# A change to a kernel

A Trainium2 kernel in raw Bass. Each change is traced through the code before it is run; then its result is given, and at the end why.

## The inputs

From the reference program:

~~~python
D_MODEL = 2048
BATCH = 1
SEQ = 256
DEPTH = 2
GRID_W = 64
CTX_LEN = 256
D_MIX = D_MODEL
SGU_WIDTH = D_MIX // 2
SGU_GROUPS = 8
SGU_GROUP_DIM = SGU_WIDTH // SGU_GROUPS
CHUNK = 128
ATTN_WIDTH = D_MIX - SGU_WIDTH
HEAD_DIM = 128
N_Q_HEADS = ATTN_WIDTH // HEAD_DIM
N_KV_HEADS = 2
KV_WIDTH = N_KV_HEADS * HEAD_DIM
Q_BLOCK = 128
ROPE_THETA = 10000.0
EPS = 1e-6
SPLIT_POINTS = (
    SGU_WIDTH,
    2 * SGU_WIDTH,
    3 * SGU_WIDTH,
    3 * SGU_WIDTH + ATTN_WIDTH,
    3 * SGU_WIDTH + ATTN_WIDTH + KV_WIDTH,
    3 * SGU_WIDTH + ATTN_WIDTH + 2 * KV_WIDTH,
)
KV_START = SPLIT_POINTS[3]
KV_END = SPLIT_POINTS[5]
D_IN = SPLIT_POINTS[5] + ATTN_WIDTH
DEPTH_2 = 4
N_MIXERS = 4
N_SSD = (DEPTH_2 + 3) // 4
N_FOX = (DEPTH_2 + 2) // 4
N_MLA = (DEPTH_2 + 1) // 4
N_S5 = DEPTH_2 // 4
ALPHA = (2.0 * DEPTH_2) ** 0.25
BETA = (8.0 * DEPTH_2) ** -0.25
LN_EPS = 1e-5
RMS_EPS = 1e-6
SSD_EXPAND = 2
SSD_D_INNER = SSD_EXPAND * D_MODEL
SSD_HEADDIM = 64
SSD_GROUPS = 8
def setup_inputs(seed=0):
    out = dict(first_inputs(seed))
    for name, value in second_inputs(seed + 1).items():
        if name != "x":
            out[name + "_2"] = value
    return out
def setup_inputs(seed=0):
    import zlib
    import numpy as np
    out = dict(_drawn_inputs(seed))
    spreads = {}
    factors = {'ctx': 5.32,
     'norm_w': 8.0,
     'b_mod': 6.511,
     'b_sgu': 8.0,
     'v_norm_w': 8.0,
     'q_norm_w': 8.0,
     'k_norm_w': 8.0,
     'ssd_conv_b_2': 200.0,
     'ssd_d_2': 200.0,
     'ssd_norm_w_2': 64.0,
     'mla_q_norm_2': 8.0,
     'mla_kv_norm_2': 8.0,
     's5_lambda_re_2': 64.0,
     's5_lambda_im_2': 64.0,
     's5_log_step_2': 64.0,
     's5_b_re_2': 64.0,
     's5_b_im_2': 64.0,
     's5_c_re_2': 64.0,
     's5_c_im_2': 64.0,
     's5_d_2': 8.0,
     's5_w_glu_2': 3.788,
     's5_b_glu_2': 64.0,
     'ssd_a_log_2': 2.813}
    for name, (base, spread) in spreads.items():
        noise = np.random.default_rng([zlib.crc32(name.encode()), seed]).standard_normal(out[name].shape)
        drawn = base * np.exp(spread * noise) if base else spread * noise
        out[name] = jnp.asarray(drawn.astype(out[name].dtype))
    for name, factor in factors.items():
        out[name] = (out[name] * factor).astype(out[name].dtype)
    return out
~~~

## The kernel

This version passes the check below. Parts that the changes do not touch are left out, as marked.

~~~python
import math
from contextlib import ExitStack
from dataclasses import dataclass, field
from typing import Any, Callable
import numpy as np
import concourse.bass as bass
from concourse import mybir
F32 = mybir.dt.float32
F32R = mybir.dt.float32r
I32 = mybir.dt.int32
ACT = mybir.ActivationFunctionType
ALU = mybir.AluOpType
AX_X = mybir.AxisListType.X
P = 128
D = 2048
KT = D // P
T = 256
# ... lines 18 to 21 left out
CHUNK = 128
# ... lines 23 to 30 left out
UNIT = UNIT_TILES * P
RING = 4
HIGH, LOW, BOTH = 0, 1, slice(0, 2)
# ... lines 34 to 39 stand in the diff
TURN = 6.2831845
# ... lines 41 to 43 left out
PARAMS = dict(
# ... lines 45 to 47 left out
    f_bias=1, mla_q_norm=4, mla_kv_norm=4, s5_d=KT, b_glu=KT,
# ... lines 49 to 55 left out
    at, out = 0, {}
# ... lines 57 to 63 left out
    def __init__(self, sem, count=0):
        self.sem, self.count = sem, count
    def take(self, n):
        share = Share(self.sem, self.count)
        self.count += n
        return share
class Share:
    def __init__(self, sem, base):
        self.sem, self.base = sem, base
    def at(self, n):
        return self.base + n
class Order:
    def __init__(self, eng, sem):
        self.eng, self.sem, self.n = eng, sem, 0
    def step(self):
        self.n = self.n + 1
        return self.n
# ... lines 81 to 96 left out
    at, out = 0, {}
# ... lines 98 to 110 left out
LAYER_ORDER = [(name, i) for name in "kv" for i in range(N_KV)] \
# ... lines 112 to 139 left out
FOX_ORDER = fox_order()
SSD_FIRST = dict(z=0, x=SSD_Z, b=2 * SSD_Z, c=2 * SSD_Z + SSD_GROUPS, dt=SSD_Z + SSD_XBC)
SSD_ORDER = ssd_order()
# ... lines 143 to 149 stand in the diff
    return out + [("z", h) for h in range(12, MLA_HEADS)]
# ... lines 151 to 155 left out
MLA_ORDER = mla_order()
S5_ORDER = s5_order()
# ... lines 158 to 162 left out
def mla_units(first):
    out = []
    for name, h in MLA_ORDER:
        section, block = MLA_PLACE[name][0], MLA_PLACE[name][1] + h
        if section == "mla_in":
            out += [first[section] + 2 * block, first[section] + 2 * block + 1]
# ... lines 169 to 176 stand in the diff
            for section, block in (LAYER_PLACE[kind],)]
# ... lines 178 to 180 left out
    for name, k, n in stream_plan():
        if name.startswith(("mod", "attn_in")) or name in ("mla_q_up", "mla_kv_up"):
            continue
        if name.startswith("gate_in"):
            units = []
# ... lines 186 to 192 left out
        if name in ("out0", "out1"):
            out += [("split", first[name] + 2 * b + i) for b in range(n) for i in (1, 0)]
# ... lines 195 to 206 stand in the diff
            out += [("split", u) for pair in by_halves(units, SSD_OUT_LEAD) for u in pair]
# ... lines 208 to 213 left out
def landings():
    count, out = [0] * RING, []
    for kind, _ in SEQUENCE:
# ... lines 217 to 223 left out
class Block:
# ... lines 225 to 236 left out
    both: Any = None
    before: Any = None
# ... lines 239 to 244 stand in the diff
class Part:
    block: Block
    end: int
    first: int = 0
def halves_first(blocks, n):
    return [Part(block, block.kt // 2) for block in blocks[:n]] + blocks
def quarters_first(blocks, n):
    return [Part(block, block.kt // 4 * (q + 1)) for q in range(3) for block in blocks[:n]] + blocks
def build(nc, ins, out):
    with ExitStack() as ctx:
        cursor = [(nc.sbuf_base + 63) // 32 * 32]
        end = nc.sbuf_usable_end
        def place(name, shape, offset, dt=F32):
# ... lines 258 to 268 left out
        norm_root = keep("norm_root", [P, T])
        w_lo = place("w_lo", [P, RING, UNIT], cursor[0], F32R)
        raw = keep("raw", [P, RING, UNIT])
        w_hi = keep("w_hi", [P, RING, UNIT], F32R)
        xT = keep("xT", [P, KT, T])
# ... lines 274 to 277 left out
        def at_work(name, shape, kb, dt=F32):
            return place(name, shape, work_at + int(kb * KB), dt)
# ... lines 280 to 284 left out
        def param(name, a=0, b=None):
            lo, hi = PARAM_AT[name]
            return params[:, lo + a:(hi if b is None else lo + b)]
# ... lines 288 to 295 left out
        multiplied = sem("multiplied")
        halves_added = sem("halves_added")
        taken = {"act": sem("taken_by_scalar"), "dve": sem("taken_by_vector")}
# ... lines 299 to 302 left out
        order = {"scalar": Order(nc.scalar, sem("scalar_order")), "vector": Order(nc.vector, sem("vector_order")),
                 "gpsimd": Order(nc.gpsimd, sem("gpsimd_order"))}
# ... lines 305 to 313 left out
        def signal(name, n):
            if name not in signals:
                signals[name] = Signal(sem(name))
            return signals[name].take(n)
# ... lines 318 to 322 left out
        block = ctx.enter_context(nc.Block())
# ... lines 324 to 354 left out
        def split_hi(act, until):
            while split_at["act"] < min(until, N_SPLIT):
                n = split_at["act"]
                act.wait_ge(landed[n % RING], LANDED[n])
                act.activation(w_hi[:, n % RING, :], raw[:, n % RING, :], ACT.Copy).then_inc(hi_ready, 1)
                split_at["act"] = n + 1
        def split_lo(dve, until):
            while split_at["dve"] < min(until, N_SPLIT):
                n = split_at["dve"]
                dve.wait_ge(hi_ready, n + 1)
                dve.tensor_tensor(w_lo[:, n % RING, :], raw[:, n % RING, :], w_hi[:, n % RING, :].bitcast(F32),
                                  ALU.subtract).then_inc(lo_ready, 1)
                split_at["dve"] = n + 1
        def flow(blocks, banks=4, late=0, tensor_side=None, scalar_early=None, vector_side=None,
# ... lines 369 to 388 left out
            for j, block in enumerate(b for b in blocks if isinstance(b, Block)):
                place = j % banks if block.place is None else block.place
                block.bank, block.both = psum[place][:, 0:block.width], psum[place].rearrange("p (v t) -> p v t", v=2)
                block.before = in_bank.get(place)
                in_bank[place] = block
            assert tile % UNIT_TILES == 0
# ... lines 395 to 400 stand in the diff
                first, at = [piece for piece in block.pieces if piece[0] <= kk][-1]
                return divmod(at + kk - first, UNIT_TILES)
            def multiply(pe, block, tiles, g):
                if block.before and tiles[0] == 0:
                    pe.wait_ge(taken[block.before.taker], block.before.count)
# ... lines 406 to 450 left out
            def add_halves(dve, block, end):
                dve.wait_ge(multiplied, end)
                if block.previous:
# ... lines 454 to 463 stand in the diff
# ... lines 464 to 470 left out
                    if taken_by(g, "act"):
                        if blocks[g].wide:
                            act.wait_ge(halves_added, blocks[g].added)
                        else:
                            act.wait_ge(multiplied, ends[g] + 1)
                        blocks[g].take(act, norm_root[:, :] if blocks[g].wide else blocks[g].bank).then_inc(taken["act"], 1)
# ... lines 477 to 482 stand in the diff
# ... lines 483 to 505 left out
        def act_rhs(width_of_block, offset=0, first=0):
            def rhs(k, part, w):
                a = (first + k) * width_of_block + offset
                return act_parts[:, part, a:a + w]
            return rhs
# ... lines 511 to 572 left out
        def mod_add(dve, layer, p, panel, bank=5, conditions=2):
# ... lines 574 to 673 left out
        def mod_col(layer, b, v):
# ... lines 675 to 681 stand in the diff
                pass
# ... lines 683 to 690 left out
            def begin_scalar(self, act, split):
                pass
            def begin_vector(self, dve, split):
                pass
# ... lines 695 to 737 left out
        def tile_of(a, first, k, width, offset):
# ... lines 739 to 761 stand in the diff
                if not half:
# ... lines 763 to 796 left out
            def scalar(self, act, r):
                if r == 10:
                    act.wait_ge(self.half_summed.sem, self.half_summed.at(1))
                    act.activation(self.half[:, :], self.sums[0], ACT.Copy, scale=2.0).then_inc(self.half_ready.sem, 1)
                if r - 1 in self.at:
# ... lines 802 to 807 stand in the diff
                dve.tensor_tensor(self.d[:, a:end, :], xT[:, a:end, :],
                                  self.half[:, :].unsqueeze(1).broadcast_to([P, end - a, T]), ALU.subtract) \
                   .then_inc(self.centred.sem, end - a)
# ... lines 811 to 828 stand in the diff
                   .then_inc(self.shifted.sem, 1)
            def scale(self, dve, p):
# ... lines 831 to 834 left out
# ... lines 835 to 840 stand in the diff
                dve.wait_ge(ordered.sem, ordered.step())
                dve.tensor_tensor(self.off[:, :], self.mean[:, :], self.half[:, :], ALU.subtract).then_inc(ordered.sem, 1)
                dve.wait_ge(ordered.sem, ordered.step())
                dve.tensor_tensor(self.off[:, :], self.off[:, :], self.off[:, :], ALU.mult).then_inc(ordered.sem, 1)
                dve.wait_ge(ordered.sem, ordered.step())
                dve.wait_ge(self.vars.sem, self.vars.at(1))
# ... lines 847 to 856 stand in the diff
                    if p + 2 < pieces:
# ... lines 858 to 866 stand in the diff
            def __init__(self):
                self.affine([(tmp0_both[:, :, k, :], [(mod_col(0, KT + k, v), mod_col(0, k, v), ("act", "dve")[v])
                                                      for v in range(2)], pair_of(act_hi, 0, 2 * k), pair_of(act_lo, 0, 2 * k))
                             for k in range(KT)])
            opened = 3 * QUARTERED
# ... lines 872 to 1021 left out
            def __init__(self):
                self.high, self.low = signal("tiles_high", KT), signal("tiles_low", KT)
# ... lines 1024 to 1038 left out
            def begin_scalar(self, act, split):
                self.split_high(act, KT - 1)
            def begin_vector(self, dve, split):
                self.split_low(dve, KT - 1)
# ... lines 1043 to 1062 left out
        def layer_flow(layer, before, behind):
# ... lines 1064 to 1091 left out
            H, G = N_Q, SGU_GROUPS
# ... lines 1093 to 1425 left out
                def take(act, ps):
                    if j:
                        act.wait_ge(k_stats.sem, k_stats.at(j))
                    act.activation(sq[:, :], ps, ACT.Square)
                    return act.activation(k[:, j, :], ps, ACT.Copy)
                return take
            def take_v(j):
                def take(act, ps):
                    if j:
                        act.wait_ge(v_turned.sem, v_turned.at(j))
                    return act.activation(v_raw[:, :], ps, ACT.Copy)
                return take
            def take_q(h):
                def take(act, ps):
                    if h == 0:
                        act.wait_ge(k_stats.sem, k_stats.at(N_KV))
                    else:
                        act.wait_ge(q_stats.sem, q_stats.at(h))
                    if h >= 2:
                        act.wait_ge(scored.sem, scored.at(h - 1))
                    act.activation(sq[:, 0:width], ps, ACT.Square)
                    return act.activation(q[:, h % 2, :], ps, ACT.Copy, scale=param("q_norm_w", layer, layer + 1))
                return take
            def take_vg(i):
                def take(act, ps):
                    act.wait_ge(*((s_turned.sem, s_turned.at(i)) if i else (v_turned.sem, v_turned.at(N_KV))))
                    return act.activation(vg[:, :], ps, ACT.Gelu_apprx_tanh)
                return take
            def take_za(i):
                def take(act, ps):
                    if i >= 2:
                        act.wait_ge(s_gated.sem, s_gated.at(i - 1))
                    return act.activation(za[i % 2][:, :], ps, ACT.Silu)
# ... lines 1459 to 1686 left out
        def ssd():
            H, G, HG = SSD_HEADS, SSD_GROUPS, SSD_HEADS // SSD_GROUPS
# ... lines 1689 to 1955 left out
                def take(act, ps):
                    i = conv_at[block]
                    if i >= 2:
                        act.wait_ge(convolved.sem, convolved.at(i - 1))
                    b = channel(block)
                    act.activation(conv_acc[i % 2][:, :], ps, ACT.Identity, scale=conv_col(block, 3),
                                   bias=param("conv_b", b, b + 1))
                    return act.activation(conv_x[i % 2][:, :], ps, ACT.Copy)
                return take
            def take_z(k):
                def take(act, ps):
                    if k // 4 in (2, 3):
                        act.wait_ge(low.sem, low.at(k // 4 - 1))
                    return act.activation(z_place(k // 4)[:, k % 4, :], ps, ACT.Silu)
                return take
# ... lines 1971 to 1975 left out
            def wait_result(pe, kk):
                if kk % 4 == 0:
                    pe.wait_ge(low.sem, low.at(kk // 4 + 1))
            blocks = []
            for kind, n in SSD_ORDER:
                take = take_dt if kind == "dt" else take_z(n) if kind == "z" else take_conv((kind, n))
                blocks.append(Block(KT, T, act_rhs(T), take, wait=None if blocks else tokens_in.wait_tile,
# ... lines 1983 to 1989 stand in the diff
# ... lines 1990 to 2003 left out
        norms = []
        ssd()
        class CausalHeads:
# ... lines 2007 to 2109 left out
            def output_blocks(self):
                def wait_tile(pe, kk):
                    pe.wait_ge(self.low_ready.sem, self.low_ready.at(kk + 1))
                return [Block(KT, T, act_rhs(T, first=KT), lambda dve, ps, b=b: add_scaled(dve, ps, b), "dve",
                              None if b else wait_tile, wide=b < KT - 1) for b in range(KT)]
        def keys(tile):
            return slice(0, P) if tile == 0 else slice(P, P + T)
        def fox():
            H = FOX_HEADS
            y = at_work("fox_y", [P, KT, T], 0)
            key_cum = at_work("fox_key_cum", [P, H, T], 16)
            q, k, v = (at_work(f"fox_{n}", [P, 2, T], 32 + 2 * i) for i, n in enumerate("qkv"))
            x, e, t, cum, low = (at_work(f"f_{n}", [P, T], 38 + i) for i, n in enumerate(("x", "e", "t", "cum", "min")))
            query_cum = at_work("fox_query_cum", [P, 2, H], 43)
            probs = [at_work(f"fox_p_{s}", [P, T + P], 44 + 1.5 * s) for s in range(2)]
            probs_t = [at_work(f"fox_pt_{s}", [P, T + P], 47 + 1.5 * s) for s in range(2)]
            v_t = [at_work(f"fox_vt_{s}", [P, T], 50 + s) for s in range(2)]
# ... lines 2127 to 2134 stand in the diff
            query_ready = signal("fox_query_ready", 1)
# ... lines 2136 to 2142 left out
            heads = CausalHeads("fox", H, slots, n_in, lambda h: blocks[at["z", h]].count, y, probs, probs_t,
# ... lines 2144 to 2164 left out
                    score(pe, h)
# ... lines 2166 to 2172 stand in the diff
                if g == lead + 7:
                    act.wait_ge(turned.sem, turned.at(1))
                    act.activation(query_cum[:, :, :], psum[7][:, 0:2 * H].rearrange("p (c h) -> p c h", c=2),
                                   ACT.Copy).then_inc(query_ready.sem, 1)
# ... lines 2177 to 2230 left out
            def gpsimd_side(pool):
                pool.wait_ge(cum_ready.sem, cum_ready.at(1))
                pool.dma_start(cum_rows[0].rearrange("(h t) -> h t", t=T), cum[r, :]).then_inc(cum_written.sem, 16)
                pool.wait_ge(cum_written.sem, cum_written.at(16))
# ... lines 2235 to 2242 stand in the diff
                        act.wait_ge(v_turned.sem, v_turned.at(h - 1))
                    return act.activation(part[:, h % 2, :], ps, ACT.Copy)
# ... lines 2245 to 2257 stand in the diff
        def mla():
            H, PAIR = MLA_HEADS, 2
            y = at_work("mla_y", [P, KT, T], 0)
            lat = at_work("mla_lat", [P, 8, T], 16)
# ... lines 2262 to 2264 left out
            q_pe, k_pe = at_work("mla_q_pe", [P, 8, T], 48), at_work("mla_k_pe", [P, T], 56)
# ... lines 2266 to 2269 left out
            probs = [at_work(f"mla_p_{s}", [P, T + P], 73 + 1.5 * s) for s in range(2)]
# ... lines 2271 to 2280 stand in the diff
# ... lines 2281 to 2299 left out
            def norm_stats(pe, n):
                pe.wait_ge(squared.sem, squared.at(n + 1))
                for b in range(4):
                    last = pe.matmul(psum[3][:, 0:T], const("over_512"), sq[n][:, b, :], start=(b == 0), stop=(b == 3))
                last.then_inc(stats.sem, 1)
# ... lines 2305 to 2312 left out
            def score(pe, h):
# ... lines 2314 to 2319 left out
                for tile in range(2):
                    cols, nk = slice(tile * P, tile * P + P), P + tile * P
                    pe.matmul(bank[:, keys(tile)], q[:, j, cols], k[:, j, 0:nk], start=True, stop=False)
                    last = pe.matmul(bank[:, keys(tile)], q_pe[rows, h // 2, cols], k_pe[rows, 0:nk],
# ... lines 2324 to 2331 stand in the diff
                if g in spins:
                    spin_multiply(pe, spins[g])
            def norm_squares(act, n):
                act.wait_ge(taken["act"], blocks[at["lat", 4 * n + 3]].count)
                act.activation(sq[n][:, :, :], lat[:, 4 * n:4 * n + 4, :], ACT.Square).then_inc(squared.sem, 1)
# ... lines 2337 to 2341 left out
            def norm_high(act, n):
                act.wait_ge(scaled.sem, scaled.at(n + 1))
                for b in range(4):
# ... lines 2345 to 2351 stand in the diff
                    act.activation(tmp[:, :], ang[:, :], ACT.Abs).then_inc(ordered.sem, 1)
                    act.wait_ge(ordered.sem, ordered.step())
# ... lines 2354 to 2364 stand in the diff
                ordered = order["vector"]
                dve.wait_ge(pos_landed.sem, pos_landed.at(16))
                dve.tensor_copy(ang[:, :], pos[:, :]).then_inc(ordered.sem, 1)
# ... lines 2368 to 2411 left out
            def soften(dve, h):
# ... lines 2413 to 2421 left out
# ... lines 2422 to 2433 stand in the diff
                for h in heads.heads_at("gate", g):
# ... lines 2435 to 2467 left out
                def take(act, ps):
                    if h >= 4:
                        act.wait_ge(scored.sem, scored.at(h - 3))
                    return act.activation(dst[:, h // 2 % 2 * 2 + h % 2, :], ps, ACT.Copy)
                return take
            def take_values(h):
                def take(act, ps):
                    if h >= 4:
                        act.wait_ge(heads.mixed.sem, heads.mixed.at(h - 2))
                    return act.activation(v_t[:, h // 2 % 2, :, :, :].rearrange("p c h d -> p (c h d)"), ps, ACT.Copy)
# ... lines 2478 to 2488 stand in the diff
                    blocks.append(Block(KT, T, act_rhs(T), take_z(h)))
                elif name == "q_pe":
                    blocks.append(Block(4, T, latent(0), take_into(q_pe[:, h, :]), wait=wait_latent(0)))
                elif name == "v":
                    blocks.append(Block(8, TT, None, take_values(h), products=multiply_values))
# ... lines 2494 to 2501 stand in the diff
        def s5():
# ... lines 2503 to 2515 left out
# ... lines 2516 to 2523 stand in the diff
# ... lines 2524 to 2761 left out
            def take_z(k):
                return lambda act, ps: act.activation(z[:, k, :], ps, ACT.Silu)
            def take_glu(b):
                return lambda act, ps: act.activation(glu[:, b, :], ps, ACT.Sigmoid, bias=param("b_glu", b, b + 1))
            def wait_y(b):
                def wait(pe, kk):
# ... lines 2768 to 2770 left out
                        pe.wait_ge(y_low.sem, y_low.at(kk + 1))
# ... lines 2772 to 2785 stand in the diff
        stage(tensor=norms[3].begin_tensor, scalar=lambda act: norms[3].begin_scalar(act, lambda i: None),
              vector=lambda dve: norms[3].begin_vector(dve, lambda i: None))
        @block.sync
        def _(sp):
# ... lines 2790 to 2854 left out
    parts = dict(
        ident=np.eye(P), ones=np.ones((P, P)), over_d=np.full((P, P), 1.0 / D),
        over_512=np.full((P, P), 1.0 / 512), over_128=np.full((P, P), 1.0 / P), rotate=rotate,
        causal=np.concatenate([np.zeros((P, P)), diagonal], 1),
        keep=np.concatenate([upto, np.ones((P, P)), upto], 1),
        cos=np.cos(angle), sin=np.sin(angle), inv_freq=inv_freq[:, None], eps_rms=col(EPS_RMS),
# ... lines 2861 to 2866 left out
    pair = lambda v: np.repeat(v[:, :, None], 2, axis=2).reshape(P, -1)
    s5 = lambda v: np.ascontiguousarray(v.reshape(S5_STATE_TILES, P).T)
    parts = dict(
        cond=np.stack([fm(a["c"][0]), fm(a["c_ctx"])], 2).reshape(P, -1),
        norm_w=np.concatenate([fm(a["norm_w"][i]) for i in range(DEPTH)], 1),
        b_mod=np.concatenate([pair(fm(a["b_mod"][i])) for i in range(DEPTH)], 1),
        v_norm_w=np.concatenate([fm(a["v_norm_w"][i]) for i in range(DEPTH)], 1),
        q_norm_w=fm(a["q_norm_w"]), k_norm_w=fm(a["k_norm_w"]),
        ln_g=fm(a["ln_g_2"]), ln_b=fm(a["ln_b_2"]),
# ... lines 2876 to 2878 left out
        f_bias=padded(a["fox_f_bias_2"][0]),
# ... lines 2880 to 2894 left out
    mla_in = a["mla_w_in_2"][0]
    q_up = a["mla_w_q_up_2"][0].reshape(512, MLA_HEADS, 192)
    kv_up = a["mla_w_kv_up_2"][0].reshape(512, MLA_HEADS, 256)
    k_pe = mla_in[:, 1024:1088]
# ... lines 2899 to 2909 left out
    for part in ("re", "im"):
# ... lines 2911 to 2932 left out
~~~

## The check

Each version is built for the chip and then run in the instruction-level simulator with its race detector on. The run must end, and the outputs must be finite and agree with the reference within bounds. A version can fail by a data race, a semaphore race, a deadlock, NaN or inf, wrong values, a read of memory that it has not written, or a refusal by the build. The simulator fills memory that was never written with NaN and refuses most reads of bytes that still belong to an earlier tile.

## Change 1, to the kernel above

~~~diff
--- before.py
+++ after.py
@@ -34,6 +34,7 @@
 AHEAD = 2
 QUARTERED = 4
 LEAD = dict(gate_in1=2, fox_in=3, mla_in=3, s5_in=2, s5_glu=4)
+OPEN = dict(fox_in=4, mla_in=4, s5_in=3)
 SSD_OUT_LEAD = 3
 EARLY_RING = 8
 LATE_RING = 4
@@ -143,7 +144,7 @@
 BLOCK_ORDER = {"fox_in": [FOX_FIRST[name] + h for name, h in FOX_ORDER],
                "ssd_in": [SSD_FIRST[name] + k for name, k in SSD_ORDER]}
 def mla_order():
-    out = [("lat", i) for i in range(8)] + [("k_pe", 0)] + [("z", h) for h in range(4)]
+    out = [("z", h) for h in range(4)] + [("lat", i) for i in range(8)] + [("k_pe", 0)]
     out += [("q_pe", i) for i in range(8)]
     for h in range(0, MLA_HEADS, 2):
         out += [("q", h), ("q", h + 1), ("k", h), ("k", h + 1), ("v", h), ("z", 4 + h // 2)]
@@ -169,8 +170,10 @@
         elif block % 2 == 0:
             out.append(first[section] + block // 2)
     return out
-def by_halves(units, n):
-    return [pair[i] for i in range(2) for pair in units[:n]] + [u for pair in units[n:] for u in pair]
+def by_halves(units, n, whole=0):
+    rest = units[whole:]
+    return [u for pair in units[:whole] for u in pair] + [pair[i] for i in range(2) for pair in rest[:n]] \
+        + [u for pair in rest[n:] for u in pair]
 def sequence():
     first, out = first_units(), []
     lead = [first[section + "0"] + 2 * (block + i) for kind, i in LAYER_ORDER[:QUARTERED]
@@ -195,12 +198,13 @@
             continue
         if name == "mla_in":
             units = mla_units(first)
-            lead = [units[2 * i:2 * i + 2] for i in range(LEAD[name])]
-            out += [("split", u) for u in by_halves(lead, LEAD[name]) + units[2 * LEAD[name]:]]
+            n = OPEN[name] + LEAD[name]
+            lead = [units[2 * i:2 * i + 2] for i in range(n)]
+            out += [("split", u) for u in by_halves(lead, LEAD[name], OPEN[name]) + units[2 * n:]]
             continue
         if name in LEAD:
             units = [[first[name] + 2 * b, first[name] + 2 * b + 1] for b in BLOCK_ORDER[name]]
-            out += [("split", u) for u in by_halves(units, LEAD[name])]
+            out += [("split", u) for u in by_halves(units, LEAD[name], OPEN.get(name, 0))]
             continue
         if name == "ssd_out":
             units = [[[first[name] + 4 * b + 2 * half + i for i in range(2)] for half in range(2)] for b in range(n)]
@@ -239,6 +243,7 @@
     count: int = 0
     shape: Any = None
     wide: bool = False
+    bias: Any = None
     added: int = 0
     previous: Any = None
 @dataclass
@@ -395,6 +400,10 @@
             unit_at[0] = tile // UNIT_TILES
             slots = len(blocks)
             opened = before.opened if before else 0
+            n_raw = before.n_raw if before else 0
+            if n_raw:
+                before.raw_blocks = blocks[:n_raw]
+                before.raw_ends = [n + 1 for n in ends[:n_raw]]
             if behind:
                 behind.attach(out_at, [b for b in blocks[out_at:] if b])
             def tile_at(block, kk):
@@ -454,10 +463,12 @@
                     dve.wait_ge(taken["act"], block.previous.count)
                 dve.reduce_sum(norm_root[:, :], block.both.rearrange("p v t -> p t v"), AX_X).then_inc(halves_added, 1)
             def taken_by(g, taker):
-                return isinstance(blocks[g], Block) and blocks[g].taker == taker
+                return g >= n_raw and isinstance(blocks[g], Block) and blocks[g].taker == taker
             def scalar(act):
                 if opened:
                     before.open_scalar(act, lambda n: split_hi(act, n0 + n))
+                elif n_raw:
+                    before.begin_scalar(act, lambda n: split_hi(act, n0 + n))
                 elif before:
                     before.begin_scalar(act, lambda i: split_hi(act, n0 + AHEAD + (i >= 3) + (i >= 5)))
                 for g in range(opened, slots):
@@ -477,6 +488,8 @@
             def vector(dve):
                 if opened:
                     before.open_vector(dve, lambda n: split_lo(dve, n0 + n))
+                elif n_raw:
+                    before.begin_vector(dve, lambda n: split_lo(dve, n0 + n))
                 elif before:
                     before.begin_vector(dve, lambda i: split_lo(dve, n0 + AHEAD + (i >= 5) + (i >= 7)))
                 for g in range(opened, slots):
@@ -675,7 +688,7 @@
             a = layer * 96 + b * 2 + v
             return modulation[:, a:a + 1]
         class Hand:
-            first_slot, counts, opened = 0, (), 0
+            first_slot, counts, opened, n_raw = 0, (), 0, 0
             def attach(self, first_slot, blocks):
                 self.first_slot, self.counts = first_slot, [block.count for block in blocks]
             def tensor(self, pe, r):
@@ -739,23 +752,80 @@
             at = (first + k) * width + offset
             return a[:, at:at + T]
         class LayerNorm(Affine):
-            def __init__(self, n, mean_bank, var_bank, out=True):
+            def __init__(self, n, mean_bank, var_bank, n_raw=0):
+                self.n, self.n_raw = n, n_raw
                 self.sums, self.var = [psum[mean_bank][:, i * T:i * T + T] for i in range(2)], psum[var_bank][:, 0:T]
                 self.d = at_work(f"ln_d{n}", [P, KT, T], 0)
-                self.half, self.mean, self.off = (at_work(f"ln_{name}{n}", [P, T], 48 + i)
+                self.half, self.mean, self.off = (at_work(f"ln_{name}{n}", [P, T], 49 + i)
                                                   for i, name in enumerate(("half", "mean", "off")))
-                self.acc = [at_work(f"ln_acc{n}_{i}", [P, T], 51 + i) for i in range(2)]
+                self.acc = [at_work(f"ln_acc{n}_{i}", [P, T], 52 + i) for i in range(2)]
+                self.shifts = at_work(f"ln_shifts{n}", [P, 8], 54)
+                if n_raw:
+                    self.raw = at_work(f"ln_raw{n}", [P, 2, KT, T + 2], 16, F32R)
+                    self.raw_high, self.raw_low = signal("tiles_whole", KT + 1), signal("tiles_whole_too", KT + 1)
                 self.added, self.squares_added = signal("ln_added", 13), signal("ln_squares_added", 3)
                 self.half_summed, self.half_ready = signal("ln_half_summed", 1), signal("ln_half_ready", 1)
                 self.centred, self.squared = signal("ln_centred", KT), signal("tiles_squared", KT)
                 self.means, self.vars, self.spread = signal("ln_means", 1), signal("tiles_summed", 1), signal("ln_spread", 1)
+                self.raw_scaled = signal("ln_spread", n_raw)
                 self.rooted = signal("tiles_rooted", 1)
                 self.shifted, self.scaled = signal("ln_shifted", KT // 2), signal("tiles_scaled", KT // 2)
                 self.at = {10: (0, 4), 11: (4, 8), 12: (8, 12), 13: (12, 13), 14: (13, 14), 15: (14, 15)}
                 self.affine([(xT[:, k:k + 2, :], [(param("ln_g", n * KT + i, n * KT + i + 1),
                                                    param("ln_b", n * KT + i, n * KT + i + 1), "act") for i in (k, k + 1)],
                               pair_of(act_hi, 0, k), pair_of(act_lo, 0, k)) for k in range(0, KT, 2)])
-                self.out = out
+                self.out = n_raw > 0
+            def weight(self, k):
+                return param("ln_g", self.n * KT + k, self.n * KT + k + 1)
+            def raw_columns_high(self, act):
+                act.wait_ge(taken["dve"], self.counts[0])
+                for i, name in enumerate(("ln_g", "ln_b")):
+                    one = act.activation(self.raw[:, 0, :, T + i], param(name, self.n * KT, self.n * KT + KT), ACT.Copy)
+                one.then_inc(self.raw_high.sem, 1)
+            def raw_columns_low(self, dve):
+                dve.wait_ge(self.raw_high.sem, self.raw_high.at(1))
+                for i, name in enumerate(("ln_g", "ln_b")):
+                    one = dve.tensor_tensor(self.raw[:, 1, :, T + i], param(name, self.n * KT, self.n * KT + KT),
+                                            self.raw[:, 0, :, T + i].bitcast(F32), ALU.subtract)
+                one.then_inc(self.raw_low.sem, 1)
+            def raw_split_high(self, act, k):
+                act.wait_ge(taken["dve"], self.counts[k])
+                act.activation(self.raw[:, 0, k, 0:T], xT[:, k, :], ACT.Copy, scale=self.weight(k)) \
+                   .then_inc(self.raw_high.sem, 1)
+            def raw_split_low(self, dve, k):
+                dve.wait_ge(self.raw_high.sem, self.raw_high.at(k + 2))
+                dve.scalar_tensor_tensor(out=self.raw[:, 1, k, 0:T], in0=xT[:, k, :], scalar=self.weight(k),
+                                         in1=self.raw[:, 0, k, 0:T].bitcast(F32), op0=ALU.mult, op1=ALU.subtract) \
+                   .then_inc(self.raw_low.sem, 1)
+            def raw_rhs(self, kk, part, w):
+                return self.raw[:, part, kk, 0:w]
+            def raw_wait(self, pe, kk):
+                if kk == 0:
+                    pe.wait_ge(taken["dve"], self.counts[KT - 2])
+                if kk == 6:
+                    self.finish_sums(pe)
+                pe.wait_ge(self.raw_low.sem, self.raw_low.at(kk + 2))
+            def raw_block(self, take, place, bias=None):
+                return Block(KT, T + 2, self.raw_rhs, take, place=place, bias=bias)
+            def raw_scale(self, dve, j):
+                ordered = order["vector"]
+                block, rest = self.raw_blocks[j], (self.half, self.off)[j % 2][:, :]
+                dve.wait_ge(multiplied, self.raw_ends[j])
+                if j >= 2:
+                    dve.wait_ge(taken["act"], self.raw_blocks[j - 2].count)
+                shift = self.shifts[:, j:j + 1]
+                if block.bias is None:
+                    dve.tensor_copy(shift, block.bank[:, T + 1:T + 2])
+                else:
+                    dve.tensor_tensor(shift, block.bank[:, T + 1:T + 2], block.bias, ALU.add)
+                dve.scalar_tensor_tensor(out=rest, in0=self.mean[:, :], scalar=block.bank[:, T:T + 1],
+                                         in1=block.bank[:, 0:T], op0=ALU.mult, op1=ALU.subtract).then_inc(ordered.sem, 1)
+                dve.wait_ge(ordered.sem, ordered.step())
+                dve.tensor_tensor(rest, rest, norm_root[:, :], ALU.mult).then_inc(self.raw_scaled.sem, 1)
+            def raw_take(self, act, j):
+                act.wait_ge(self.raw_scaled.sem, self.raw_scaled.at(j + 1))
+                self.raw_blocks[j].take(act, (self.half, self.off)[j % 2][:, :], self.shifts[:, j:j + 1]) \
+                    .then_inc(taken["act"], 1)
             def sum(self, pe, half):
                 pe.wait_ge(self.added.sem, self.added.at((7, 13)[half]))
                 one = pe.matmul(self.sums[half], const("over_d"), self.acc[half][:, :], start=True, stop=not half)
@@ -802,6 +872,10 @@
                     self.square(act, *self.at[r - 1])
                 if r == 15:
                     self.square(act, *self.at[15])
+                if r == 1 and self.n_raw:
+                    self.raw_columns_high(act)
+                if 1 <= r < KT and self.n_raw:
+                    self.raw_split_high(act, r - 1)
             def centre(self, dve, a, end):
                 dve.wait_ge(self.half_ready.sem, self.half_ready.at(1))
                 dve.wait_ge(taken["dve"], self.counts[end - 1])
@@ -811,18 +885,39 @@
             def vector(self, dve, r):
                 if r in self.at:
                     self.centre(dve, *self.at[r])
+                if r == 1 and self.n_raw:
+                    self.raw_columns_low(dve)
+                if 1 <= r < KT and self.n_raw:
+                    self.raw_split_low(dve, r - 1)
             def begin_tensor(self, pe):
+                if not self.n_raw:
+                    self.finish_sums(pe)
+            def finish_sums(self, pe):
                 pe.wait_ge(taken["dve"], self.counts[KT - 1])
                 pe.matmul(self.sums[1], const("over_d"), xT[:, KT - 1, :], start=False, stop=True) \
                   .then_inc(self.means.sem, 1)
                 self.sum_squares(pe, KT - 1).then_inc(self.vars.sem, 1)
             def begin_scalar(self, act, split):
                 self.square(act, KT - 1, KT)
+                if self.n_raw:
+                    self.raw_split_high(act, KT - 1)
+                    split(4)
                 act.wait_ge(self.spread.sem, self.spread.at(1))
                 act.activation(norm_root[:, :], norm_root[:, :], ACT.Sqrt, bias=const("eps_ln")).then_inc(self.rooted.sem, 1)
                 def ready(act, p):
                     act.wait_ge(self.scaled.sem, self.scaled.at(p + 1))
-                self.make_parts(act, ready, split, self.out)
+                if not self.n_raw:
+                    self.make_parts(act, ready, split, self.out)
+                    return
+                split(5)
+                def between(i):
+                    split({1: 6, 2: 7, 3: 8, 4: 9, 6: 10}.get(i, 0))
+                    if i in self.raw_at:
+                        self.raw_take(act, self.raw_at[i])
+                self.make_parts(act, ready, between)
+                for j in range(len(self.raw_at), self.n_raw):
+                    self.raw_take(act, j)
+            raw_at = {3: 0, 4: 1, 6: 2}
             def shift(self, dve, p):
                 x = xT[:, 2 * p:2 * p + 2, :]
                 dve.tensor_tensor(x, x, self.mean[:, :].unsqueeze(1).broadcast_to([P, 2, T]), ALU.subtract) \
@@ -835,6 +930,9 @@
             def begin_vector(self, dve, split):
                 ordered = order["vector"]
                 self.centre(dve, KT - 1, KT)
+                if self.n_raw:
+                    self.raw_split_low(dve, KT - 1)
+                    split(3)
                 dve.wait_ge(self.means.sem, self.means.at(1))
                 dve.scalar_tensor_tensor(out=self.mean[:, :], in0=self.half[:, :], scalar=0.5, in1=self.sums[1],
                                          op0=ALU.mult, op1=ALU.add).then_inc(ordered.sem, 1)
@@ -847,10 +945,14 @@
                 dve.tensor_tensor(norm_root[:, :], self.var, self.off[:, :], ALU.subtract).then_inc(self.spread.sem, 1)
                 for p in range(2):
                     self.shift(dve, p)
+                if self.n_raw:
+                    split(4)
                 dve.wait_ge(self.rooted.sem, self.rooted.at(1))
                 dve.reciprocal(norm_root[:, :], norm_root[:, :]).then_inc(ordered.sem, 1)
                 dve.wait_ge(ordered.sem, ordered.step())
                 pieces = KT // 2
+                if self.n_raw:
+                    split(5)
                 for p in range(pieces + 1):
                     if p < pieces:
                         self.scale(dve, p)
@@ -858,9 +960,14 @@
                         self.shift(dve, p + 2)
                     if p >= 2 and self.out:
                         self.make_low(dve, p - 2)
-                    split(p)
+                    if self.n_raw:
+                        split({1: 6, 2: 7, 3: 8, 4: 9, 6: 10}.get(p, 0))
+                        if p + 1 in self.raw_at:
+                            self.raw_scale(dve, self.raw_at[p + 1])
                 if self.out:
                     self.make_low(dve, pieces - 1)
+                for j in range(len(self.raw_at), self.n_raw):
+                    self.raw_scale(dve, j)
             def wait_tile(self, pe, k):
                 pe.wait_ge(self.low.sem, self.low.at(k // 2 + 1))
         class FirstInput(Affine):
@@ -1983,7 +2090,7 @@
                                     place=len(blocks) % 2))
             blocks += halves_first([Block(2 * KT, T, result, lambda dve, ps, b=b: add_scaled(dve, ps, b), "dve",
                                           None if b else wait_result, place=b % 3, wide=b < KT - 1) for b in range(KT)], SSD_OUT_LEAD)
-            norms.append(LayerNorm(0, 6, 7))
+            norms.append(LayerNorm(0, 6, 7, OPEN["fox_in"]))
             first_out = n_in + SSD_OUT_LEAD
             def tensor_out(pe, g):
                 tensor_side(pe, g)
@@ -2127,8 +2234,8 @@
             stat = [at_work(f"fox_stat_{s}", [P, 8], 52 + 0.25 * s) for s in range(2)]
             held = at_work("fox_held", [P, H, T], 53)
             cum_rows = nc.dram_tensor("cum_rows", [1, H * T], F32, kind="Internal").ap()
-            lead = LEAD["fox_in"]
-            at = {block: g + lead for g, block in enumerate(FOX_ORDER)}
+            lead, n_raw = LEAD["fox_in"], OPEN["fox_in"]
+            at = {block: g if g < n_raw else g + lead for g, block in enumerate(FOX_ORDER)}
             r = slice(0, H)
             cum_written, cum_landed = signal("cum_written", 16), signal("cum_landed", 16)
             soft, cum_ready, turned = signal("dt_soft", 1), signal("decays_ready", 1), signal("decays_turned", 1)
@@ -2166,7 +2273,7 @@
             def scalar_early(act, g):
                 if g == lead + 1:
                     ordered = order["scalar"]
-                    act.wait_ge(taken["act"], blocks[lead].count)
+                    act.wait_ge(taken["act"], blocks[at["f", 0]].count)
                     act.activation(e[r, :], x[r, :], ACT.Abs).then_inc(ordered.sem, 1)
                     act.wait_ge(ordered.sem, ordered.step())
                     act.activation(e[r, :], e[r, :], ACT.Exp, scale=-1.0).then_inc(soft.sem, 1)
@@ -2235,8 +2342,8 @@
                 pool.dma_start(key_cum[:, :, :].rearrange("p h t -> p (h t)"),
                                cum_rows[0].partition_broadcast(P)).then_inc(cum_landed.sem, 16)
                 s5_make_matrices(pool)
-            def take_f(act, ps):
-                return act.activation(x[r, :], ps[r, :], ACT.Identity, bias=param("f_bias")[r, :])
+            def take_f(act, ps, shift):
+                return act.activation(x[r, :], ps[r, :], ACT.Identity, scale=-1.0, bias=shift[r, :])
             def take_part(part, h):
                 def take(act, ps):
                     if h >= 2:
@@ -2245,13 +2352,18 @@
                 return take
             def take_z(h):
                 return lambda act, ps: act.activation(y[:, h, :], ps, ACT.Silu)
+            def take_raw_z(h):
+                return lambda act, ps, shift: act.activation(y[:, h, :], ps, ACT.Silu, scale=-1.0, bias=shift)
             parts = dict(q=q, k=k, v=v)
-            blocks = []
-            for name, h in FOX_ORDER:
-                take = take_f if name == "f" else take_z(h) if name == "z" else take_part(parts[name], h)
-                blocks.append(Block(KT, T, act_rhs(T), take, wait=None if blocks else norms[0].wait_tile, wide=True))
-            blocks = halves_first(blocks, lead) + heads.output_blocks()
-            norms.append(LayerNorm(1, 4, 5))
+            blocks = [norms[0].raw_block(take_f if name == "f" else take_raw_z(h), (1, 0, 2, 3)[g], param("f_bias") if name == "f" else None)
+                      for g, (name, h) in enumerate(FOX_ORDER[:n_raw])]
+            blocks[0].wait = norms[0].raw_wait
+            for name, h in FOX_ORDER[n_raw:]:
+                take = take_z(h) if name == "z" else take_part(parts[name], h)
+                blocks.append(Block(KT, T, act_rhs(T), take, wide=True,
+                                    wait=None if len(blocks) > n_raw else norms[0].wait_tile))
+            blocks = blocks[:n_raw] + halves_first(blocks[n_raw:], lead) + heads.output_blocks()
+            norms.append(LayerNorm(1, 4, 5, OPEN["mla_in"]))
             flow(blocks, before=norms[0], behind=norms[1], out_at=n_in, tensor_side=tensor_side, scalar_early=scalar_early, vector_side=vector_side,
                  gpsimd_side=gpsimd_side)
         fox()
@@ -2271,10 +2383,11 @@
             probs_t = [at_work(f"mla_pt_{s}", [P, T + P], 76 + 1.5 * s) for s in range(2)]
             stat = [at_work(f"mla_stat_{s}", [P, 8], 79 + 0.25 * s) for s in range(2)]
             spin = at_work("mla_spin", [P, 2, T], 16)
-            pos = at_work("mla_pos", [P, T], 23, I32)
-            ang, turns, tmp = [at_work(f"mla_{n}", [P, T], 1 + i) for i, n in enumerate(("ang", "turns", "tmp"))]
-            lead = LEAD["mla_in"]
-            at = {block: g + lead for g, block in enumerate(MLA_ORDER)}
+            pos = at_work("mla_pos", [P, T], 61, I32)
+            ang, turns, tmp = [at_work(f"mla_{n}", [P, T], 8 + i) for i, n in enumerate(("ang", "turns", "tmp"))]
+            lead, n_raw = LEAD["mla_in"], OPEN["mla_in"]
+            at = {block: g if g < n_raw else g + lead for g, block in enumerate(MLA_ORDER)}
+            base = at["lat", 0]
             n_in = len(MLA_ORDER) + lead
             pos_landed = signal("pos_landed", 16)
             reduced, tables = signal("rope_reduced", 1), signal("rope_tables", 1)
@@ -2324,8 +2437,8 @@
                                      start=False, stop=True)
                 last.then_inc(scored.sem, 1)
             def tensor_side(pe, g):
-                if g - lead in (5, 9):
-                    norm_stats(pe, 0 if g - lead == 5 else 1)
+                if g - base in (5, 9):
+                    norm_stats(pe, 0 if g - base == 5 else 1)
                 heads.tensor_steps(pe, g)
                 for h in heads.heads_at("score", g):
                     score(pe, h)
@@ -2345,7 +2458,7 @@
                     last = act.activation(lat_hi[:, 4 * n + b, :], lat[:, 4 * n + b, :], ACT.Copy, scale=norm_weight(n, b))
                 last.then_inc(high.sem, 1)
             def scalar_early(act, g):
-                if g == lead + 3:
+                if g == base + 3:
                     ordered = order["scalar"]
                     act.wait_ge(reduced.sem, reduced.at(1))
                     act.activation(table[:, 1, :], ang[:, :], ACT.Sin)
@@ -2354,11 +2467,11 @@
                     act.activation(table[:, 0, :], tmp[:, :], ACT.Sin, scale=-1.0, bias=const("half_pi")) \
                        .then_inc(tables.sem, 1)
                 for n in range(2):
-                    if g == lead + 5 + 4 * n:
+                    if g == base + 5 + 4 * n:
                         norm_squares(act, n)
-                    if g == lead + 6 + 4 * n:
+                    if g == base + 6 + 4 * n:
                         norm_root_of(act, n)
-                    if g == lead + 7 + 4 * n:
+                    if g == base + 7 + 4 * n:
                         norm_high(act, n)
                 heads.scalar_steps(act, g)
             def angles(dve):
@@ -2422,12 +2535,12 @@
                 dve.wait_ge(softened.sem, softened.at(h + 1))
                 heads.maximum(dve, h)
             def vector_side(dve, g):
-                if g == lead + 1:
+                if g == base + 1:
                     angles(dve)
                 for n in range(2):
-                    if g == lead + 6 + 4 * n:
+                    if g == base + 6 + 4 * n:
                         norm_scale(dve, n)
-                    if g == lead + 7 + 4 * n:
+                    if g == base + 7 + 4 * n:
                         norm_low(dve, n)
                 if g - 1 in spins:
                     rope(dve, spins[g - 1])
@@ -2478,11 +2591,14 @@
                 return take
             def take_z(h):
                 return lambda act, ps: act.activation(y[:, h, :], ps, ACT.Silu)
-            blocks = []
-            for name, h in MLA_ORDER:
+            def take_raw_z(h):
+                return lambda act, ps, shift: act.activation(y[:, h, :], ps, ACT.Silu, scale=-1.0, bias=shift)
+            blocks = [norms[1].raw_block(take_raw_z(h), (1, 2, 0, 3)[h]) for _, h in MLA_ORDER[:n_raw]]
+            blocks[0].wait = norms[1].raw_wait
+            for name, h in MLA_ORDER[n_raw:]:
                 if name == "lat":
                     blocks.append(Block(KT, T, act_rhs(T), take_into(lat[:, h, :]),
-                                        wait=None if blocks else norms[1].wait_tile))
+                                        wait=None if h else norms[1].wait_tile))
                 elif name == "k_pe":
                     blocks.append(Block(KT, T, act_rhs(T), take_into(k_pe[:, :])))
                 elif name == "z":
@@ -2494,8 +2610,8 @@
                 else:
                     n = 0 if name == "q" else 1
                     blocks.append(Block(4, T, latent(4 * n), take_pair(q if name == "q" else k, h), wait=wait_latent(n)))
-            blocks = halves_first(blocks, lead) + heads.output_blocks()
-            norms.append(LayerNorm(2, 4, 5))
+            blocks = blocks[:n_raw] + halves_first(blocks[n_raw:], lead) + heads.output_blocks()
+            norms.append(LayerNorm(2, 4, 5, OPEN["s5_in"]))
             flow(blocks, banks=3, before=norms[1], behind=norms[2], out_at=n_in, tensor_side=tensor_side, scalar_early=scalar_early, vector_side=vector_side,
                  gpsimd_side=gpsimd_side)
         mla()
@@ -2516,8 +2632,8 @@
             phase, growth, co_re, co_in, lam_r, lam_i = s5_table
             halves = [[a[:, n * KT * T:(n + 1) * KT * T].rearrange("p (k t) -> p k t", t=T) for a in (act_hi, act_lo)]
                       for n in range(2)]
-            lead = LEAD["s5_in"]
-            at = {block: g + lead for g, block in enumerate(S5_ORDER)}
+            lead, n_raw = LEAD["s5_in"], OPEN["s5_in"]
+            at = {block: g if g < n_raw else g + lead for g, block in enumerate(S5_ORDER)}
             n_in = len(S5_ORDER) + lead
             first_glu = n_in + LEAD["s5_glu"]
             names = ("widened", "wide_ready", "turned", "rounded", "fraction", "tables",
@@ -2772,14 +2888,19 @@
                 return wait
             def wait_out(pe, kk):
                 pe.wait_ge(low2.sem, low2.at(kk + 1))
+            def take_raw_u(k):
+                return lambda act, ps, shift: act.activation(u[:, k, :], ps, ACT.Identity, scale=-1.0, bias=shift)
+            raw_blocks = [norms[2].raw_block(take_raw_u(k), (0, 1, 3)[k]) for _, k in S5_ORDER[:n_raw]]
+            raw_blocks[0].wait = norms[2].raw_wait
             blocks = [Block(KT, T, act_rhs(T), (take_u if name == "u" else take_z)(k),
-                            wait=None if (name, k) != S5_ORDER[0] else norms[2].wait_tile) for name, k in S5_ORDER]
-            blocks = halves_first(blocks, lead)
+                            wait=None if (name, k) != S5_ORDER[n_raw] else norms[2].wait_tile, place=g % 2)
+                      for g, (name, k) in enumerate(S5_ORDER[n_raw:])]
+            blocks = raw_blocks + halves_first(blocks, lead)
             blocks += halves_first([Block(KT, T, act_rhs(T, first=KT), take_glu(b), wait=wait_y(b) if b in (0, 2) else None,
                                           place=(0, 1, 4, 5)[b] if b < 4 else None) for b in range(KT)], LEAD["s5_glu"])
             blocks += [Block(KT, T, act_rhs(T), lambda dve, ps, b=b: add_scaled(dve, ps, b), "dve",
                              None if b else wait_out, wide=b < KT - 1) for b in range(KT)]
-            norms.append(LayerNorm(3, 4, 5, out=False))
+            norms.append(LayerNorm(3, 4, 5))
             flow(blocks, banks=2, before=norms[2], behind=norms[3], out_at=first_glu + KT, tensor_side=tensor_side, scalar_early=scalar_early, vector_side=vector_side,
                  gpsimd_side=gpsimd_side)
         s5()
~~~

### Trace

**Step 1. The diff, hunk by hunk.**
- Constants: `OPEN = dict(fox_in=4, mla_in=4, s5_in=3)` counts "raw" blocks per flow.
- `mla_order`: four `z` blocks move to the front.
- `by_halves`, `sequence`: the first `whole` blocks stream both of their weight units together; the lead by halves follows.
- `Block.bias`, and in `flow`: `n_raw`, `raw_blocks`, `raw_ends`; `taken_by` skips `g < n_raw`; `begin_scalar` and `begin_vector` receive absolute split counts.
- `Hand`: default `n_raw = 0`.
- `LayerNorm`: `half`, `mean`, `off` at 49 to 51 KB, `acc` at 52 and 53, `shifts` at 54; new F32R `raw` of `[P, 2, KT, T + 2]` at 16 KB; signals `tiles_whole`, `tiles_whole_too`, and further counts of `ln_spread`; raw methods on all three engines; `finish_sums` moves into `raw_wait`.
- ssd, fox, mla, s5: new norms, slot maps, raw blocks, takes with `scale=-1.0, bias=shift`; `mla_pos` goes to 61 KB, `ang` and its fellows to 8 KB; s5 places alternate `g % 2`.

**Step 2. Weight order.** For fox, `by_halves(units, 3, 4)` yields blocks 0 to 3 whole (units 0 to 7), then the first halves of blocks 4 to 6, their second halves, then the rest. `blocks[:n_raw] + halves_first(blocks[n_raw:], lead)` consumes in the same order. With two units per block of 16 tiles, a unit holds 8 tiles. In mla, `n = OPEN + LEAD` = 7 blocks lead and `units[2 * n:]` follows. The orders agree.

**Step 3. Slot indices.** `at = g if g < n_raw else g + lead`: blocks from n_raw on sit behind `lead` Parts, three in fox and mla. Block 4 of fox is slot 7, which is what the formula gives. In mla, `lat 0` has index 4 and slot 7, so `base = 7`; earlier offsets from `lead`, when `lat` was first, become offsets from `base`. Consistent.

**Step 4. The arithmetic.** The matmul of a raw block over g·x columns gives S, with columns T and T+1 giving Σw·g and Σw·b. `raw_scale` forms (mean·G − S)·root in `rest`, and the take applies `scale=-1.0` and adds `shift`. That is root·(S − mean·G) + B, the normed projection. For `f`, `block.bias` is added into `shift`. The `scalar_tensor_tensor` has one PSUM tensor input (`block.bank[:, 0:T]`); its PSUM `[P, 1]` is a pointer scalar, which by the Trainium skill's PSUM page does not count towards the one-tensor limit. The width 258 fits one bank. The values are right if the operands are intact.

**Step 5. Signals.** `raw_scaled = signal("ln_spread", n_raw)` follows `spread` on one semaphore. Both are incremented by VectorE, `spread` first in `begin_vector`, raw ones afterwards, so `at(j + 1)` matches. `raw_high.at(1)` covers the columns and `at(k + 2)` tile k; ScalarE increments in that order: columns at r=1, tiles 0 to 14 for r=1 to 15, tile 15 in `begin_scalar`. Total 17 = KT + 1. Counts hold.

**Step 6. `rest` reuse.** `raw_scale(2)` rewrites `half` used by j=0 and waits `taken["act"]` for block 0's count first. ScalarE performs take 0 at i=3 and DVE scale 2 at p=5; the take needs only scale 0 at p=2. No cycle shows here.

**Step 7. Bytes of `raw` against the next stage's tiles.** `raw` takes 2·16·258·4 = 33024 bytes per partition, from 16 KB to 48.25 KB. The half `part` 1 starts 16512 bytes in, at 32.125 KB. `half` at 49 KB is clear of it. In fox, however, `x, e, t, cum, low` are at `38 + i`, and q, k, v at 32 to 38 KB. Which of these is written while PE still reads `raw`?

The q, k, v takes come only from `g >= n_raw`, after `begin_scalar` has done every raw take; take 3 has VectorE's wait on `raw_ends[3]` behind it, so `raw` is finished. These close.

`take_f` is different: it is itself a raw take and writes `x[r, :]` at 38 KB.

**Step 8. Which raw block is `f`?** The old line was `act.wait_ge(taken["act"], blocks[lead].count)` before the Abs of `x`, and `blocks[lead]` after `halves_first` was `FOX_ORDER[0]`. So `f` is j=0; the new comprehension, which handles `"f"` only among the first four, agrees. `raw_at = {3: 0, 4: 1, 6: 2}` puts its take at i=3, the earliest.

**Step 9. What orders `take_f` behind PE's reads?** `raw_take(act, 0)` waits `raw_scaled.at(1)`. The increment comes from `raw_scale(dve, 0)`, which waits `multiplied` for `raw_ends[0]`, block 0 alone. Blocks 1, 2 and 3 use the same `raw_rhs`, `self.raw[:, part, kk, 0:w]`.

Could the weight splits order it? At i=3 ScalarE runs `split(8)`, hi splits of units 0 to 7. With `RING = 4`, unit 7 reuses the slot of unit 3, so at most a finished unit 3 is implied, that is blocks 0 and 1. The line that guards slot reuse is left out, but reuse of unit 3's slot cannot imply units 4 to 7 are consumed. On VectorE, at p=2, `split(7)` and then `raw_scale(dve, 0)`: the low part of unit 7 is not made until p=3. So block 3's second half cannot be complete because of that signal, and blocks 2 and 3 remain free to run beside the take.

**Step 10. Do the bytes meet?** `x` covers 38 to 39 KB, that is 6016 to 7040 bytes into `part` 1. Tile kk spans 1032 bytes: tile 5 is 5160 to 6192, tile 6 is 6192 to 7224. `x` thus covers the end of low tile 5 and most of low tile 6, on partitions 0 to H−1 (`r = slice(0, H)`), which PE reads on all 128. Blocks 2 and 3 read those tiles in units 4 and 6, with no wait between. This is a ScalarE write beside a TensorE read of the same SBUF bytes, with only block 0 ordered. If the write comes first, block 3's sum also takes in values of `f`. The engines run independently, as the Trainium skill's overview states, so only a semaphore could order the pair, and none covers it.

**Step 11. Remaining places.** The raw z takes in fox and mla write `y` at 0 to 16 KB, over `ln_d`; `raw_scale` stands after the `vars` wait, so PE's sums of `d` squares are finished. `ang` at 8 to 11 KB misses `y` rows 0 to 3, and `pos` at 61 KB misses `raw`. `fox_held` at 53 KB overlays `shifts`; its writers are left out. The placement of s5's `u` is also left out, as are the ssd buffers beneath `raw`. These are not needed for the verdict.

**Step 12. Weighing.** Counts, shapes and arithmetic hold. The fault is the write of `f_x` inside the low half of `raw` while raw blocks 2 and 3 may still be multiplying. It lacks an ordering on every schedule, so the race detector should report it before any wrong value is compared. Forecast: a data race in the fox stage.

Verdict before the run: it fails with a data race (chance of passing: 7 in 100).

### Result

The version failed with a data race.

~~~text
RaceCondition: Single-core race (core 0)
WRITE(f_x_19712) without proper synchronization with prior op READ(ln_raw0_11396) which is PE instruction #11893, but this WRITE is only synchronized with PE instructions through #11828.
Prior Instruction I-19925 :  PE Matmult out=[dt.float32@psum_all_set+1536:[[4096, 128], [1, 258]]] in=[dt.float32r@ln_raw0_11396_set+5418:[[8256, 128], [1, 258]], dt.float32r@w_hi_56_set+640:[[4096, 128], [1, 128]]] start_tensor_calc=False stop_tensor_calc=False tile_size=(128, 128) tile_position=(0, 0) 
Current Instruction I-23027 : ACT Activation wait:S[ln_spread]>=3 out=[dt.float32@f_x_19712_set:[[256, 16], [1, 256]]] in=[dt.float32@ln_half0_11390_set:[[256, 16], [1, 256]], dt.float32@ln_shifts0_11395_set:[[8, 16], [1, 1]], -1, 0] func=ActivationFunctionType.Identity  update:S[taken_by_scalar]++1
~~~

## Trying a fix

Steps 9 and 10 found this. Offset 5418 is 4128 + 5·258, low tile 5; PSUM offset 1536 is bank 3, block 3. `f_x` from column 0 of `shifts` is take 0. `raw_take` must wait for the last raw block; placed there, all flows share it.

~~~diff
--- before.py
+++ after.py
@@ -824,4 +824,5 @@
                 dve.tensor_tensor(rest, rest, norm_root[:, :], ALU.mult).then_inc(self.raw_scaled.sem, 1)
             def raw_take(self, act, j):
+                act.wait_ge(multiplied, self.raw_ends[-1])
                 act.wait_ge(self.raw_scaled.sem, self.raw_scaled.at(j + 1))
                 self.raw_blocks[j].take(act, (self.half, self.off)[j % 2][:, :], self.shifts[:, j:j + 1]) \
~~~

Every raw take now follows the last read of `raw`. The new risk is a deadlock: at i=3 ScalarE has run `split(8)`, and VectorE reaches `split(8)` at p=3 needing no raw take before it, so the at most eight raw units can finish; `raw_scale(2)` comes at p=5. Likely the left-out DMA and `make_parts` lines add no cycle. Hidden overlaps in mla or s5, whose placements are partly left out, remain the larger risk. Chance of passing: 68 in 100.

The patched version passed the check.

The pass bears out the missing order and shows no deadlock; the patched version was not run on a chip. The wait cures the fault but orders more than needed: the raw z takes write `y`, from 0 to 16 KB, clear of `raw`, yet in mla they now give up their overlap with later raw blocks. The wait inside `take_f` alone would mend fox; there `f` is the first raw take and the z takes follow it on ScalarE, so they would be held behind the raw blocks by that wait too.

## Why change 1 failed

The rule is that a write over a shared operand must be ordered behind its last reader, not only behind the block being taken. It follows from the code and from the Trainium skill's overview page, by which engines synchronize only through semaphores. Before the change there was no `ln_raw` tile, and `f` read through `act_rhs`. A chip could be harmed too: block 3 may multiply values of `f`; not run.

The trace in hindsight. Steps 7 to 10 decided it, with the right write, bytes and readers. Step 10 is false where it says "with only block 0 ordered": step 9's own ring argument orders blocks 0 and 1. The message's gap of 65 instructions likely fits that: at three products a tile (inferred), 48 for block 2 and 16 to 18 into block 3, where tile 5 follows five tiles of three; block 1 as well would make about 113.

Step 8's claim that `f` is j=0 is settled by the message's operands. Step 9's ring-reuse guard rested on left-out lines. The `ln_spread` wait of 3 is one above what the printed signals give (1 + 1); left-out lines may explain it. Step 11's doubts over `fox_held` and s5's `u` caused no failure in the patched version.

To carry over. When a change lays a buffer over the next stage's work area and several matmul blocks read it, check each early taker's destination bytes against the buffer, and whether its wait covers the last reading block, not just its own.
